# A change to a kernel

A Trainium2 kernel in raw Bass. Each change is traced through the code before it is run; then its result is given, and at the end why.

## The inputs

From the reference program:

~~~python
D_MODEL = 1024
BATCH = 1
SEQ = 1024
DEPTH = 1
DEC_BATCH = 8
DEC_SEQ = 8
PAST_LEN = 2048
PAGE_SIZE = 128
N_HEADS = 8
HEAD_DIM = 64
ATT_WIDTH = N_HEADS * HEAD_DIM
IDX_HEADS = 8
IDX_DIM = 64
TOPK_MAX = 256
Q_BLOCK = 128
HG_HEADS = 4
HG_DK = 128
HG_DV = 128
HG_QK_WIDTH = HG_HEADS * HG_DK
HG_WIDTH = HG_HEADS * HG_DV
HG_CHUNK = 64
PLE_DIM = 256
RMS_EPS = 1e-6
IN_SPLITS = (ATT_WIDTH, ATT_WIDTH, ATT_WIDTH, ATT_WIDTH, IDX_HEADS * IDX_DIM, IDX_DIM, IDX_HEADS, HG_QK_WIDTH, HG_QK_WIDTH, HG_WIDTH, HG_WIDTH, D_MODEL, D_MODEL)
N_IN = sum(IN_SPLITS)
kernel_name = "hybrid_dsa_hgrn2_gated_merge_step"
_drawn_inputs = setup_inputs
def setup_inputs(seed: int = 0) -> dict:
    key = jax.random.key(seed)
    ks = jax.random.split(key, 24)
    n_pages = PAST_LEN // PAGE_SIZE
    n_used = DEC_BATCH * n_pages
    n_phys = n_used + n_used // 4
    def nrm(k, shape, scale):
        return jax.random.normal(k, shape, jnp.float32) * scale
    perm = jax.random.permutation(ks[0], n_phys)
    page_table = perm[:n_used].reshape(DEC_BATCH, n_pages).astype(jnp.int32)
    lb_noise = nrm(ks[1], (DEPTH + 1, HG_QK_WIDTH), 0.3)
    hgrn_lb_logits = lb_noise.at[DEPTH].add(1.0)
    return {
        "x_prompt": nrm(ks[2], (BATCH, SEQ, D_MODEL), 1.0),
        "x_sample": nrm(ks[3], (DEC_BATCH, DEC_SEQ, D_MODEL), 1.0),
        "p_prompt": nrm(ks[4], (DEPTH, BATCH, SEQ, PLE_DIM), 1.0),
        "p_sample": nrm(ks[5], (DEPTH, DEC_BATCH, DEC_SEQ, PLE_DIM), 1.0),
        "cache_k": nrm(ks[6], (DEPTH, n_phys, PAGE_SIZE, N_HEADS, HEAD_DIM), 1.0),
        "cache_v": nrm(ks[7], (DEPTH, n_phys, PAGE_SIZE, N_HEADS, HEAD_DIM), 1.0),
        "cache_kidx": nrm(ks[8], (DEPTH, n_phys, PAGE_SIZE, IDX_DIM), 1.0),
        "state_hgrn": nrm(ks[9], (DEPTH, DEC_BATCH, HG_HEADS, HG_DK, HG_DV), 0.5),
        "page_table": page_table,
        "g_pre": 1.0 + nrm(ks[10], (DEPTH, D_MODEL), 0.05),
        "g_post": 1.0 + nrm(ks[11], (DEPTH, D_MODEL), 0.05),
        "w_in": nrm(ks[12], (DEPTH, D_MODEL, N_IN), D_MODEL ** -0.5),
        "hgrn_lb_logits": hgrn_lb_logits,
        "hgrn_norm_g": 1.0 + nrm(ks[13], (DEPTH, HG_DV), 0.05),
        "w_branch_a": nrm(ks[14], (DEPTH, ATT_WIDTH, D_MODEL), ATT_WIDTH ** -0.5),
        "w_branch_b": nrm(ks[15], (DEPTH, HG_WIDTH, D_MODEL), HG_WIDTH ** -0.5),
        "w_out": nrm(ks[16], (DEPTH, D_MODEL, D_MODEL), D_MODEL ** -0.5),
        "w_ple_gate": nrm(ks[17], (DEPTH, D_MODEL, D_MODEL), D_MODEL ** -0.5),
        "w_ple_proj": nrm(ks[18], (DEPTH, PLE_DIM, D_MODEL), PLE_DIM ** -0.5),
    }
def setup_inputs(seed=0):
    import zlib
    import numpy as np
    out = dict(_drawn_inputs(seed))
    spreads = {}
    factors = {}
    for name, (base, spread) in spreads.items():
        noise = np.random.default_rng([zlib.crc32(name.encode()), seed]).standard_normal(out[name].shape)
        drawn = base * np.exp(spread * noise) if base else spread * noise
        out[name] = jnp.asarray(drawn.astype(out[name].dtype))
    for name, factor in factors.items():
        out[name] = (out[name] * factor).astype(out[name].dtype)
    return out
~~~

## The kernel

This version passes the check below. Parts that the changes do not touch are left out, as marked.

~~~python
import concourse.bass as bass
from concourse import mybir
from contextlib import ExitStack
fp32 = mybir.dt.float32
bf16 = mybir.dt.bfloat16
f32r = mybir.dt.float32r
i32 = mybir.dt.int32
u8 = mybir.dt.uint8
ALU = mybir.AluOpType
ACT = mybir.ActivationFunctionType
AX = mybir.AxisListType
P = 128
D = 1024
KD = D // P
SEQ, BS, TS = 1024, 8, 8
NS = BS * TS
NT = SEQ + NS
QT = SEQ // P
TILES = QT + 1
H, HD = 8, 64
AW = H * HD
HP = AW // P
TOPK = 256
FIRST_SEL = TOPK // P
HH = 4
PAST, PAGE = 2048, 128
NPG = PAST // PAGE
SK = PAST + NS
# ... lines 29 to 32 left out
WC = 256
NW = 2
TC = 384
LEVELS = 7
# ... lines 37 to 41 left out
def hybrid_layer(nc, x_p, x_s, p_p, p_s, ck, cv, cki, st, pt, g_pre, g_post, w_in, lbl, hg_g, w_a, w_b, w_o,
                 w_pg, w_pp, y_p, y_s, k_p, v_p, ki_p, s_p, k_s, v_s, ki_s, s_s):
    with ExitStack() as ctx:
        WORDS = 53210
        base = -(-nc.sbuf_base // 64) * 64
        places = []
        def place_at(a, words):
            assert a + words <= WORDS, a + words
            pad = a % 8
            places.append(nc.alloc_sbuf_tensor_at(f"buf{len(places)}", [P, pad + words], fp32,
                                                  offset=base + 4 * (a - pad)))
# ... lines 53 to 55 left out
        def take(words):
            a = top[0]
            top[0] += words
            return place_at(a, words)
        ident = take(128)
        ones = take(128)
        LEVELM = top[0]
# ... lines 63 to 69 stand in the diff
        epst = take(1)
        hgg = take(1)
        lbl_t = take(8).rearrange("p (r h) -> p r h", r=2)
        lb = take(HH)
        omlb = take(HH)
        pt_sb = take(NPG * BS).bitcast(i32)
        ss = take(TILES)
        rs = take(TILES * 2)
        stat = take(5)
        neg_half = take(1)
        lm_f = take(P)
        def rounded(name, start, k, n):
            t = nc.alloc_sbuf_tensor_at(name, [P, k * n], f32r, offset=base + 4 * start)
            return t[:, :].rearrange("p (k n) -> p k n", k=k)
        take(-top[0] % 16)
        HN = top[0]
        take(KD * NT)
        hn_lo = rounded("hn_lo", HN, KD, NT)
        Y = top[0]
        hn_hi = rounded("hn_hi", Y, KD, NT)
        take(KD * NT)
# ... lines 91 to 93 left out
        take(4 * KD * WC)
        W0 = top[0]
        wbuf = [take(KD * WC).rearrange("p (k n) -> p k n", k=KD) for _ in range(NW)]
# ... lines 97 to 105 left out
        NXB = 6
# ... lines 107 to 116 left out
        mb_s = xm(SK // 2).bitcast(bf16)
# ... lines 118 to 140 left out
        NJ = QT - FIRST_SEL + 1
# ... lines 142 to 146 left out
        qz_at = ZS + n_isc + 2 * SK + 7 * NJ + 7
# ... lines 148 to 152 left out
        qiS = xq(HP * NS).rearrange("p (k t) -> p k t", k=HP)
        pgi = [xq(4 * 64).rearrange("p (g d) -> p g d", g=4) for _ in range(NPI)]
        xq = at(ZS + n_isc + SK + 7 * NJ)
        both = xq(2 * SK)
        junk, cums = both[:, 0:SK], both[:, SK:2 * SK]
        more = xq(SK // 2).bitcast(bf16)
        qT = at(Z)(HP * NT).rearrange("p (k t) -> p k t", k=HP)
        attT = qT
        assert HP * NT <= 5 * NT
        xq = at(ZS)
        KT = xq(HP * NT).rearrange("p (k t) -> p k t", k=HP)
        VN = xq(TILES * AW).rearrange("p (i n) -> p i n", i=TILES)
        KN = VN
        NPP, PTC = 3, 2
        xf = at(Y)
        Pp = [xf(SEQ) for _ in range(NPP)]
        PTp = [xf(SEQ).rearrange("p (j t) -> p j t", t=P) for _ in range(2)]
        KTb = [xf(HP * 512).rearrange("p (k t) -> p k t", k=HP) for _ in range(2)]
        PTs = [xf(512).rearrange("p (j t) -> p j t", j=4) for _ in range(PTC)]
        Psm = xf(SK)
        outm = xf(P)
        mx, nm, rsum, rinv = [xf(4) for _ in range(4)]
        smx, srs, (snm, sri) = xf(8), xf(2), [xf(1) for _ in range(2)]
        n_near = (Z - Y - 3 * SEQ - 2 * SEQ - 2 * HP * 512 - PTC * 512 - SK - P - 28) // AW
        near = [xf(AW) for _ in range(n_near)]
        NPB = NPG + 1
# ... lines 179 to 185 stand in the diff
        C = HH * P
        def four(a):
            return a.rearrange("p (h t) -> p h t", h=HH)
        dec, hv = KT, VN
        xg = at(HN)
        hq = xg(HH * NT).rearrange("p (k t) -> p k t", k=HH)
# ... lines 192 to 196 left out
        KdN = [four(xd(C)) for _ in range(2)]
        S = [four(xd(C)) for _ in range(2)]
# ... lines 199 to 202 left out
        G = [dec] + [None] * LEVELS
        for l in list(range(3, LEVELS + 1)) + [1, 2]:
# ... lines 205 to 207 left out
        S0 = [four(xh(C)) for _ in range(2)]
        hvm = [xh(C) for _ in range(2)]
        S1 = [four(xh(C)) for _ in range(2)]
        xs_ = at(HN)
        sg = [xs_(NT) for _ in range(2)]
        gt = [xs_(NT) for _ in range(2)]
        att_lo, att_hi = rounded("att_lo", Z, HP, NT), rounded("att_hi", Y + HH * NT, HP, NT)
        o_lo, o_hi = rounded("o_lo", Y, HH, NT), rounded("o_hi", HN + 4 * NT, HH, NT)
        NGL = 3
        xn = at(ZS + HP * NT + TILES * AW)
        gl = [xn(NT) for _ in range(NGL)]
# ... lines 219 to 223 left out
        UN = [xo(D) for _ in range(4)] + [xo2(D) for _ in range(4)] + [xp(D)]
# ... lines 225 to 230 left out
        NPT = 4
# ... lines 232 to 257 left out
        t_slots("qi", w_in, KD, O_QI, AW)
        segment("idx")
        t_slots("hv", w_in, KD, O_HV, AW)
        t_slots("ma", w_in, KD, O_MA, 3 * D // 4)
        NOVER = len(slots) - mark
        t_slots("ga", w_in, KD, O_GA, AW)
        t_slots("hg", w_in, KD, O_HG, AW)
        t_slots("hq", w_in, KD, O_HQ, AW)
        t_slots("hf", w_in, KD, O_HF, AW)
# ... lines 267 to 269 left out
        t_slots("q", w_in, KD, O_Q, AW)
        n_slots("k", w_in, O_K, AW)
        segment("qk")
        n_slots("v", w_in, O_V, AW)
        segment("v")
        SPLIT = len(units)
        for kind, mat in (("ya", w_a), ("yb", w_b)):
            for c in range(0, D, WC):
                t_slots(kind, mat, HP, c, WC, c // P)
        segment("merge")
        UO = len(units)
        for mat in (w_o, w_pg):
            for c in range(0, D, WC):
                units.append((mat, KD, c, WC))
        FREED_BY_ACT = {"ki", "q", "k", "v", "hq", "hf", "hv", "ga", "hg", "ma", "mb"}
        slab, n_slabs = {}, 0
# ... lines 286 to 291 stand in the diff
            kind = slots[n][0]
            kept_rows += [(n, "hk"), (n, "f")] if kind == "hf" else [(n, kind)]
        NK = len(kept_rows)
        SILU = ("ga", "hg", "hq")
        unit_end = {s_[2]: n for n, s_ in enumerate(slots)}
        NMS = 2 * KD
        tail_steps = [("norm", 0), ("mix", 0), ("norm", 1), ("mix", 1), ("norm", 2), ("mix", 2), ("norm", 3), ("mix", 3),
# ... lines 299 to 304 left out
        back = [slab["ga"] + k for k in range(HP)]
        gate_no = {}
        for kind, x in tail_steps:
# ... lines 308 to 479 left out
        HUGE = 3.0e38
# ... lines 481 to 508 left out
        def sem(name):
            if name not in made:
                made[name] = ctx.enter_context(nc.semaphore(name))
            return made[name]
# ... lines 513 to 522 left out
        def ring_kept(e):
            return sem(f"ring2_kept_{keeper(e)}"), kept_no[e]
        def serial(eng):
            count = {}
            def run(ins, s_, wait=True):
                count[s_.name] = count.get(s_.name, 0) + 1
                ins.then_inc(s_, 1)
                if wait:
                    eng.wait_ge(s_, count[s_.name])
# ... lines 532 to 541 stand in the diff
                c = x // 4
# ... lines 543 to 550 stand in the diff
                    run(copy(PTs[x % PTC], o), done)
                else:
                    run(copy(PTs[x % PTC][0:NS, 0, :], o[0:NS, 0, :]), done)
            elif kind == "T":
                nj = min(4, att_steps[a][0] + 1 - 4 * x)
                run(copy(PTp[a % 2][:, 4 * x:4 * x + nj, :], o.rearrange("p (j t) -> p j t", t=P)[:, 0:nj, :]), done)
            elif kind == "A":
                i, k = att_pairs[a]
                run(copy(attT[:, k, P * i:P * i + P], o[:, 0:P]), done)
            else:
                run(copy(attT[:, :, SEQ + TS * a:SEQ + TS * a + TS],
                         o[:, 0:HP * TS].rearrange("p (k q) -> p k q", k=HP)), done)
        def page_load(eng, dst, cache, b, g, s_):
            r = eng.value_load(pt_sb[0:1, b * NPG + g:b * NPG + g + 1], min_val=0, max_val=cache.shape[1] - 1)
            eng.dma_start(dst, cache[0][bass.ds(r, 1), :, :, :].rearrange("a p h d -> p (a h d)")).then_inc(s_, 16)
        def idx_load(eng, x, own, name):
# ... lines 567 to 569 left out
            if x >= NPI:
                eng.wait_ge(sem("ring_full"), idx_ring["T", x - NPI] + 1)
            for g in own[x % 2]:
                col = b * NPG + 4 * c + g
                r = eng.value_load(pt_sb[0:1, col:col + 1], min_val=0, max_val=cki.shape[1] - 1)
                eng.dma_start(pgi[x % NPI][:, g, :], cki[0][bass.ds(r, 1), :, :].rearrange("a p d -> p (a d)"))\
# ... lines 576 to 585 left out
        def _(sp):
# ... lines 587 to 591 left out
            def x_load(i):
                if i >= NXB:
                    sp.wait_ge(sem("x_turned"), i - NXB + 1)
                sp.dma_start(xt[i % NXB][0:rows_of(i), :], x_rows(i)).then_inc(sem(f"row_load{i % NXB}"), 16)
            x_load(0)
            sp.dma_start(gpre, g_pre[0:1, :].broadcast_to([P, D])).then_inc(sem("g_rows_load"), 16)
# ... lines 598 to 654 left out
            for b in range(NGB):
                sp.wait_ge(sem(f"gate_stored{b}"), 16 * len(range(b, NK, NGB)))
            for x in range(2):
                page_load(sp, kpage[x], ck, 0, x, sem(f"kpage_load{x}"))
            for n in (seg["qk"][1] - 1, seg["qk"][1] - 2):
                sp.wait_ge(*freed(n))
# ... lines 661 to 667 stand in the diff
                        continue
                    if n >= NKP:
                        sp.wait_ge(sem("ring2_full"), ring_no["K", (n - NKP) // NPG, (n - NKP) % NPG] + 1)
                    page_load(sp, kpage[n % NKP], ck, b, x, sem(f"kpage_load{n % NKP}"))
                    if n == NKP - 1:
                        for n_ in (seg["v"][1] - 1, seg["v"][1] - 2):
# ... lines 674 to 676 left out
                if (kind, x) == ("S", 0) and b >= BS - HH:
# ... lines 678 to 680 left out
            sp.wait_ge(sem("ring2_full"), ring_no["S", BS - 1, n_pch - 1] + 1)
# ... lines 682 to 684 left out
            sp.wait_ge(sem("ring2_full"), len(ring_no))
# ... lines 686 to 690 left out
            def gates_to(m):
                nonlocal ngl
                for g in range(ngl, min(m, len(back))):
                    if g >= NGL:
                        u = g - NGL + 1
                        sp.wait_ge(*((sem("att_gated"), u) if u <= HP else (sem("gate_used"), u - HP)))
# ... lines 697 to 719 left out
            sp.wait_ge(sem("merged"), NMS)
            def p_load(i):
                src = p_p[0, 0, P * i:P * i + P, :] if i < QT else p_s[0].rearrange("b t d -> (b t) d")
                sp.dma_start(ptile[i % NPT][0:rows_of(i), :], src).then_inc(sem(f"row_load{i % NPT}"), 16)
            for i in range(NPT):
                p_load(i)
            sp.dma_start(gpost, g_post[0:1, :].broadcast_to([P, D])).then_inc(sem("g_rows_load"), 16)
            units_to(UO + 3)
            for i in range(NPT, TILES):
                sp.wait_ge(sem("p_turned"), i - NPT + 1)
# ... lines 730 to 750 left out
        def _(pool):
            run = serial(pool)
            s_ = sem("consts")
            run(nc.gpsimd.memset(ident, 0.0), s_)
            run(nc.gpsimd.affine_select(out=ident, in_=ident, compare_op=ALU.not_equal, fill=1.0, base=0,
                                        pattern=[[-1, P]], channel_multiplier=1), s_)
            run(nc.gpsimd.memset(epst, EPS), sem("first_consts"))
            ns = 0
            def split_to(m):
                nonlocal ns
                for u in range(ns, min(m, len(units))):
# ... lines 762 to 766 left out
                    run(nc.gpsimd.tensor_copy(hi, raw), s_)
                    step = 2 if w == WC else kc
                    for k in range(0, kc, step):
                        ks = slice(k, k + step)
                        run(nc.gpsimd.tensor_tensor(lo[:, ks], raw[:, ks], hi[:, ks].bitcast(fp32), ALU.subtract),
                            s_ if k + step < kc else sem("w_split"))
                ns = max(ns, m)
            split_to(2)
            run(nc.gpsimd.memset(ones, 1.0), s_)
            run(nc.gpsimd.memset(neg_half, -0.5), s_)
            def mask(view, tests):
                run(nc.gpsimd.memset(view, 1.0), s_)
                for base, cm, pattern in tests:
                    run(nc.gpsimd.affine_select(out=view, in_=view, compare_op=ALU.is_ge, fill=0.0, base=base,
                                                pattern=pattern, channel_multiplier=cm), s_)
            run(nc.gpsimd.memset(q_eq, 0.0), s_)
            for d in range(-7, 8):
                run(nc.gpsimd.affine_select(out=q_eq, in_=q_eq, compare_op=ALU.not_equal, fill=1.0, base=8 * d,
                                            pattern=[[-1, NS]], channel_multiplier=1), s_)
            for k in range(HP):
                mask(head_of[32 * k:32 * k + 32].rearrange("p (h d) -> p h d", h=2),
                     [(0, 1, [[-TS, 2], [0, HD]]), (TS - 1, -1, [[TS, 2], [0, HD]])])
            run(nc.gpsimd.memset(row_of, 0.0), s_)
            for h in range(2):
                run(nc.gpsimd.affine_select(out=row_of, in_=row_of, compare_op=ALU.not_equal, fill=1.0,
# ... lines 792 to 802 stand in the diff
            for x in range(NPI):
                idx_load(pool, x, POOL_PAGES, "idx_pages_pool")
            for at_, (kind, x, part) in enumerate(mixed):
                if kind == "T":
                    idx_load(pool, x + NPI, POOL_PAGES, "idx_pages_pool")
                elif kind == "D" and (x[1], part[0]) == (0, 0):
# ... lines 809 to 814 left out
                elif kind == "I":
                    i = idx_steps[x][0]
                    if x + 1 == NI or idx_steps[x + 1][0] != i:
                        pool.wait_ge(sem("idx_summed"), x + 1)
                        v = isc_p[:, ioff[i] + P * i:ioff[i] + P * (i + 1)]
                        run(nc.gpsimd.affine_select(out=v, in_=v, compare_op=ALU.is_ge, fill=FLOOR, base=0,
                                                    pattern=[[-1, P]], channel_multiplier=1), sem("idx_masked"))
            pool.wait_ge(sem("idx_sample_kept"), 5)
            v = isc_s[0:NS, PAST:SK]
            run(nc.gpsimd.affine_select(out=v, in_=v, compare_op=ALU.is_ge, fill=FLOOR, base=0,
                                        pattern=[[-1, NS]], channel_multiplier=1), sem("idx_masked"))
            run(nc.gpsimd.affine_select(out=v.rearrange("p (b q) -> p b q", b=BS),
                                        in_=v.rearrange("p (b q) -> p b q", b=BS), compare_op=ALU.is_ge, fill=FLOOR,
                                        base=TS - 1, pattern=[[TS, BS], [0, TS]], channel_multiplier=-1),
                sem("idx_masked"))
            pool.wait_ge(sem("stored"), 16 * 2)
            for i in range(FIRST_SEL):
                v = mb_p[:, moff[i]:moff[i + 1]]
                run(nc.gpsimd.memset(v, 0.0), s_)
                run(nc.gpsimd.affine_select(out=v, in_=v, compare_op=ALU.is_ge, fill=-BIG, base=P * i,
                                            pattern=[[-1, P * (i + 1)]], channel_multiplier=1),
                    s_ if i < FIRST_SEL - 1 else sem("causal_bias"))
            n_silu = 0
            for g, (n, kind) in enumerate(kept_rows):
# ... lines 839 to 841 left out
                if kind in SILU:
                    pool.wait_ge(*freed(n))
                    run(nc.gpsimd.tensor_tensor(gb[g % NGB], gb[g % NGB], zt[n_silu % 2], ALU.mult), sem("gate_silu"))
                    n_silu += 1
            split_to(SPLIT)
            for l in range(LEVELS):
# ... lines 848 to 853 left out
                run(nc.gpsimd.affine_select(out=right, in_=right, compare_op=ALU.is_ge, fill=0.0, base=0,
                                            pattern=[[-blk, nb], [0, half]], channel_multiplier=1), s_)
                run(nc.gpsimd.affine_select(out=right, in_=right, compare_op=ALU.is_ge, fill=0.0, base=half - 1,
                                            pattern=[[blk, nb], [0, half]], channel_multiplier=-1), s_)
# ... lines 858 to 861 left out
            pool.wait_ge(sem("topk_bias"), NJ)
            pool.wait_ge(sem("ring2_full"), ring_no["K", 0, 7] + 1)
            for n in range(BS * NPG):
                if n >= NVP:
                    pool.wait_ge(sem("vpage_used"), n - NVP + 1)
                page_load(pool, vpage[n % NVP], cv, n // NPG, n % NPG, sem(f"vpage_load{n % NVP // 2}"))
            pool.wait_ge(sem("hg_decay_rows"), 16 * HH)
            for l in range(LEVELS):
                if l >= 1:
                    pool.wait_ge(sem("hg_decay"), l)
                for g in groups_at(l):
                    pool.wait_ge(sem("hg_pairs"), pair_no[l, groups[g][1] - 1] + 1)
                    kl = side(hk, g, l, False)
                    run(nc.gpsimd.tensor_tensor(kl, kl, decay(g, l, True), ALU.mult), sem("hg_keys"))
            for k in range(HP):
                pool.wait_ge(sem(f"gate_load{k % NGL}"), 16 * (k // NGL + 1))
                run(nc.gpsimd.tensor_tensor(attT[:, k, :], attT[:, k, :], gl[k % NGL], ALU.mult), sem("att_gated"))
# ... lines 879 to 905 left out
        def _(pe):
            mm = nc.tensor.matmul
# ... lines 908 to 1002 left out
            def first_turns(r):
# ... lines 1004 to 1013 left out
                else:
                    pe.wait_ge(sem("ring_free"), 3)
                    o = ring()
                    mm(o[0:NS, 0:NS], rep_h[0:H, :], wT[0:H, :], start=True, stop=True).then_inc(sem("ring_full"), 1)
            for kind, x, part in mixed:
# ... lines 1019 to 1051 left out
                elif kind == "W":
# ... lines 1053 to 1056 left out
                    pe.wait_ge(sem("smp_ring_free"), smp_no["S", x] + 1)
# ... lines 1058 to 1079 left out
            def scores_of_two(m):
# ... lines 1081 to 1084 left out
                for c in range(0, nk, 512):
                    w = min(512, nk - c)
                    if c:
                        for e in borrowed[m]:
                            pe.wait_ge(*ring_kept(e))
# ... lines 1090 to 1095 left out
            def ring2(e):
                if e in after_bias:
                    pe.wait_ge(sem("att_max"), after_bias[e])
                if before_in_bank[e]:
                    pe.wait_ge(*ring_kept(before_in_bank[e]))
                return ring_bank(e)
            pe.wait_ge(sem("topk_bias"), NJ)
            for e in plan:
# ... lines 1104 to 1106 left out
                elif kind == "T":
# ... lines 1108 to 1112 left out
                    last.then_inc(sem("ring2_full"), 1)
                elif kind == "A":
                    for t_ in (turns(2 * b), turns(2 * b + 1)):
                        for t__ in t_:
                            pe.wait_ge(*ring_kept(t__))
                    o, (i, k) = ring2(e), att_pairs[b]
                    for j in range(i + 1):
                        for h in range(2):
                            last = mm(o[64 * h:64 * h + 64, 0:P], VN[:, j, HD * (2 * k + h):HD * (2 * k + h) + HD],
                                      PTp[h][:, j, :], start=j == 0, stop=j == i, skip_group_check=True)
                    last.then_inc(sem("ring2_full"), 1)
                elif kind == "K":
                    n = b * NPG + x
                    pe.wait_ge(sem(f"kpage_load{n % NKP}"), 16 * (n // NKP + 1))
                    o = ring2(e).rearrange("p (k t) -> p k t", k=HP)
                    for k in range(HP):
                        last = tr(o[:, k, :], kpage[n % NKP][:, P * k:P * k + P], ident)
                    last.then_inc(sem("ring2_full"), 1)
                elif kind == "S":
                    c, w = chunks_s[x]
                    if x < 4:
                        for g in range(4 * x + 2, 4 * x + 4):
                            pe.wait_ge(*ring_kept(("K", b, g)))
                    if b == 0 and x == 0:
                        pe.wait_ge(sem("queries_spread"), 1)
# ... lines 1138 to 1148 stand in the diff
                    o = ring2(e).rearrange("p (j t) -> p j t", t=P)
                    for j in range(4 * x, min(4 * x + 4, NPB)):
                        w = P if j < NPG else NS
                        last = tr(o[0:w, j - 4 * x, :], Psm[:, P * j:P * j + w], ident)
                    last.then_inc(sem("ring2_full"), 1)
                elif kind == "V":
                    if b >= 1 and x == 0:
                        pe.wait_ge(sem("smp_outm"), b)
                    pe.wait_ge(*ring_kept(("P", b, x)))
                    for j in range(4 * x, min(4 * x + 4, NPB)):
# ... lines 1159 to 1161 left out
                        for k in range(HP):
                            r = P if j < NPG else NS
                            v_ = vpage[n % NVP] if j < NPG else VN[0:NS, QT, :]
                            last = mm(bank(7)[32 * k:32 * k + 32, 0:P], PTs[x % PTC][0:r, j - 4 * x, 32 * k:32 * k + 32],
                                      v_[0:r, P * k:P * k + P], start=j == 0, stop=j == NPG, skip_group_check=True)
                        last.then_inc(sem("vpage_used") if j < NPG else sem("smp_pv"), 1)
                elif kind == "O":
                    pe.wait_ge(sem("smp_outm"), b + 1)
                    mm(ring2(e)[:, 0:HP * TS], outm, row_of, start=True, stop=True).then_inc(sem("ring2_full"), 1)
            for e in latest.values():
                pe.wait_ge(*ring_kept(e))
            pe.wait_ge(sem("hg_rows"), 16 * 2 * HH)
            def pairs(l, i):
# ... lines 1175 to 1179 left out
                for h in range(HH):
                    last = mm(o[0:r, h, 0:r], hk[:, h, t], hq[:, h, t], start=True, stop=True)
# ... lines 1182 to 1232 left out
            def sample_state(b):
                pe.wait_ge(sem(f"state_load{b % 2}"), 16 * (b // 2 + 1))
                o = four(bank(0))
                for h in range(HH):
                    last = mm(o[:, h, TS * b:TS * b + TS], S0[b % 2][:, h, :],
                              hq[:, h, SEQ + TS * b:SEQ + TS * b + TS], start=False, stop=b == BS - 1,
                              skip_group_check=True)
# ... lines 1240 to 1274 left out
            pe.wait_ge(sem("att_split"), HP)
# ... lines 1276 to 1288 left out
            def done(last, n, u, s_):
                if n % TILES == TILES - 1:
                    last.then_inc(sem("unit_used"), 1)
                else:
                    last.then_inc(s_, 1)
            def high(k):
                return mix_hi[k // 4][:, k % 4, :]
            def product(o, x, wt, i, ks, w, t0=0, first=True, final=True):
                terms = [(x[0], wt[0]), (x[0], wt[1]), (x[1], wt[0])]
                steps = [(k, x_, w_) for k in ks for x_, w_ in terms]
                for m, (k, x_, w_) in enumerate(steps):
                    last = mm(o, x_(k)[:, P * i:P * i + rows_of(i)], w_[:, k, t0:t0 + w], start=first and m == 0,
# ... lines 1301 to 1304 left out
            def out_u(c, i, ks):
# ... lines 1306 to 1308 left out
                    if n >= 4:
                        pe.wait_ge(sem("u_kept"), n - 3)
                o = bank(4 + n % 4)[0:rows_of(i), 0:WC]
                final = ks[-1] == KD - 1
                last = product(o, mix_x, (w_hi[u % 2], w_lo[u % 2]), i, ks, WC, first=ks[0] == 0, final=final)
                if final:
# ... lines 1315 to 1321 stand in the diff
                for k in range(2):
                    last = tr(o[:, k, 0:r], ptile[i % NPT][0:r, P * k:P * k + P], ident[0:r, 0:r])
                last.then_inc(sem("p_turned"), 1)
            def turn_h(i):
                r = rows_of(i)
                pe.wait_ge(sem("h_ready"), i + 1)
# ... lines 1328 to 1333 left out
            def out_gate(c, i):
# ... lines 1335 to 1342 left out
                done(product(o[:, WC:2 * WC], emb_x, (wpp_hi, wpp_lo), i, range(2), WC, WC * c), n, u,
# ... lines 1344 to 1349 left out
            pe.wait_ge(sem("merged"), NMS)
# ... lines 1351 to 1372 left out
        def _(act):
# ... lines 1374 to 1382 left out
            def row_root(i):
                r = rows_of(i)
                act.wait_ge(sem(f"row_load{i % NXB}"), 16 * (i // NXB + 1))
                run(A(sq_junk[0:r, :], xt[i % NXB][0:r, :], ACT.Square, accum_out=ss[0:r, i:i + 1]), ch)
                run(A(rs[0:r, i:i + 1], ss[0:r, i:i + 1], ACT.Sqrt, scale=1.0 / D, bias=epst[0:r, :]), sem("x_root"))
# ... lines 1388 to 1442 left out
            for kind, x, part in mixed:
# ... lines 1444 to 1463 left out
                elif kind == "I":
# ... lines 1465 to 1469 left out
                    run(A(rel[x % NREL][:, 0:w], o[:, 0:w], ACT.Relu, scale=HD ** -0.5), sem("ring_free"))
# ... lines 1471 to 1488 left out
            for g, (n, kind) in enumerate(kept_rows):
# ... lines 1490 to 1499 left out
                elif kind == "hk":
                    run(A(d0, p0, ACT.Sigmoid, scale=-1.0), ch)
                    run(A(d1, p1, ACT.Sigmoid, scale=-1.0), ch)
                    run(A(gb[g % NGB], gb[g % NGB], ACT.Copy, scale=omlb[:, h:h + 1]), sem("hk_ready"))
# ... lines 1504 to 1521 left out
            for n in range(*seg["qk"]):
                if slots[n][0] == "k":
                    act.wait_ge(sem("topk_bias"), NJ)
# ... lines 1525 to 1534 left out
            for e in plan:
                kind, b, x = e
                if kind == "E":
# ... lines 1538 to 1540 left out
                    run(A(p_, p_, ACT.Exp, bias=nm[:, b % 4:b % 4 + 1], scale=-1.0,
                          accum_out=rsum[:, b % 4:b % 4 + 1]), sem("att_exp"))
                elif kind == "X":
                    act.wait_ge(sem("smp_max"), b + 1)
                    p_ = Psm[:, 0:SK // 2] if x == 0 else Psm[:, SK // 2:SK]
                    run(A(p_, p_, ACT.Exp, bias=snm, scale=-1.0, accum_out=srs[:, x:x + 1]), sem("smp_exp"))
# ... lines 1547 to 1573 left out
            def rescale(h):
# ... lines 1575 to 1579 left out
                run(A(d1, p1, ACT.Ln, scale=1.0 / P, bias=epst), sem("hn_mean"))
                run(A(gt[h % 2], gt[h % 2], ACT.Exp, scale=-0.5), sem("hn_rescale"))
# ... lines 1582 to 1592 left out
                act.wait_ge(sem("merged"), KD + blk + 1)
# ... lines 1594 to 1631 left out
        def _(dve):
# ... lines 1633 to 1641 left out
            def norm_rows(i):
# ... lines 1643 to 1645 left out
                run(V.scalar_tensor_tensor(out=x_, in0=x_, scalar=rs[0:r, TILES + i:TILES + i + 1], in1=gpre[0:r, :],
                                           op0=ALU.mult, op1=ALU.mult), sem("x_normed"))
# ... lines 1648 to 1675 left out
            run(V.tensor_scalar(omlb, lb, -1.0, 1.0, ALU.mult, ALU.add), sem("omlb_ready"))
            dve.wait_ge(sem("consts_done"), 1)
            dve.wait_ge(sem("ring_free"), 2)
            run(V.tensor_scalar(wis[:, 0:QT, :], kiN[:, 0:QT, 64:KIW], H ** -0.5, None, ALU.mult), sem("wis_ready"))
            run(V.tensor_scalar(wis[0:NS, QT, :], kiN[0:NS, QT, 64:KIW], H ** -0.5, None, ALU.mult), sem("wis_ready"))
# ... lines 1681 to 1707 left out
            for kind, x, part in mixed:
                if kind == "B":
                    spread()
                elif kind == "I":
# ... lines 1712 to 1716 left out
                    if h == 0:
                        run(V.tensor_scalar(dst, src, wis[:, i, 0:1], None, ALU.mult), sem("idx_summed"))
                    else:
                        run(V.scalar_tensor_tensor(out=dst, in0=src, scalar=wis[:, i, h:h + 1], in1=dst, op0=ALU.mult,
                                                   op1=ALU.add), sem("idx_summed"))
# ... lines 1722 to 1736 left out
            def count(op, thr):
                for j, v in enumerate(views):
                    r = v.shape[0]
                    t = 0.0 if thr is None else thr.bitcast(fp32)[0:r, j:j + 1]
                    run(V.tensor_scalar(marks[j][0:r], v, t, None, op, ALU.add, accum_out=CN[0:r, j:j + 1]), ch,
                        wait=j == NJ - 1)
# ... lines 1743 to 1756 left out
            def bias(j):
# ... lines 1758 to 1768 left out
                run(V.tensor_scalar(dst, eq, -1.0, BIG, ALU.add, ALU.mult), sem("topk_bias"))
            dve.wait_ge(sem("idx_masked"), NJ + 1)
# ... lines 1771 to 1777 left out
            for h in range(H):
                p0 = 64 * (h % 2)
                src = qT[p0:p0 + 64, h // 2, SEQ:NT].rearrange("p (b q) -> p b q", b=BS)
                run(V.tensor_copy(Qz[p0:p0 + 64, h // 2, :, h % 2, :], src), ch if h < H - 1 else sem("queries_spread"))
            dve.wait_ge(sem("causal_bias"), 1)
            dve.wait_ge(sem("unit_used"), SPLIT)
            for e in plan:
                kind, b, x = e
                if kind == "R":
# ... lines 1787 to 1789 left out
                    if b >= NPP:
                        dve.wait_ge(sem("ring2_full"), ring_no[turns(b - NPP)[-1]] + 1)
                    run(V.tensor_tensor_reduce(out=p_[:, 0:nk], in0=bank(2 * (b % 2), 2)[:, 0:nk],
                                               in1=mb_p[:, moff[i]:moff[i + 1]], scale=-1.0, scalar=HUGE,
                                               op0=ALU.add, op1=ALU.min, accum_out=nm[:, b % 4:b % 4 + 1]), sem("att_max"))
                elif kind == "N":
# ... lines 1796 to 1799 left out
                    run(V.tensor_scalar(p_, p_, rinv[:, q:q + 1], None, ALU.mult), sem("att_normed"))
                elif (kind, x) == ("X", 0):
                    run(V.tensor_reduce(snm, smx[:, 0:5], AX.X, ALU.min), sem("smp_max"))
                elif kind == "M":
# ... lines 1804 to 1807 left out
                    run(V.scalar_tensor_tensor(out=outm, in0=bank(7)[:, 0:P], scalar=sri, in1=head_of, op0=ALU.mult,
                                               op1=ALU.mult), sem("smp_outm"))
                elif e in ring_no and keeper(e) == "dve":
                    ring_copy(dve, run, V.tensor_copy, e)
            dve.wait_ge(sem("ring2_full"), len(ring_no))
            run(V.memset(S[0], 0.0), sem("hg_state_zero"))
            def decays(l):
                n = G[l + 1].shape[2]
                two = G[l][:, :, 0:2 * n].rearrange("p h (n two) -> p h n two", two=2)
                run(V.tensor_tensor(G[l + 1], two[:, :, :, 0], two[:, :, :, 1], ALU.mult), sem("hg_decay"))
            def scale(l, g):
                if l == 0:
                    t = slice(*tokens(g))
                    run(V.tensor_tensor(hq[:, :, t], hq[:, :, t], dec[:, :, t], ALU.mult), sem("hg_q"))
                else:
                    q = side(hq, g, l - 1, True)
                    run(V.tensor_tensor(q, q, decay(g, l - 1, False), ALU.mult), sem("hg_q"))
            def collect(l, i):
# ... lines 1826 to 1830 left out
                if l < 0:
                    run(V.tensor_tensor(a_, o, ident[0:r, 0:r].unsqueeze(1).broadcast_to([r, HH, r]), ALU.mult),
# ... lines 1833 to 1836 left out
                        for v in (a_, levelm[0:r, l, :, 0:r], o)]
                run(V.copy_predicated(*cols), sem("hg_pairs_kept"))
            for l in [-1] + list(range(LEVELS)):
                for g in groups_at(l):
                    for i in range(*groups[g]):
                        collect(l, i)
# ... lines 1843 to 1850 stand in the diff
                    dve.wait_ge(sem("hg_supdate"), b - 1)
                run(V.tensor_scalar(hvm[b % 2][0:NS, :], hv[0:NS, QT, :], b_of[0:NS, b:b + 1], None, ALU.mult),
                    sem("hg_values"))
            values(0)
            values(1)
            for i in range(QT):
# ... lines 1857 to 1860 left out
                for h in range(HH):
                    run(V.scalar_tensor_tensor(out=S[(i + 1) % 2][:, h, :], in0=S[i % 2][:, h, :],
                                               scalar=G[LEVELS][:, h, i:i + 1], in1=u_[:, h, :], op0=ALU.mult,
                                               op1=ALU.add), ch if h < HH - 1 else sem("hg_state"))
# ... lines 1865 to 1869 left out
                for h in range(HH):
                    run(V.scalar_tensor_tensor(out=S1[b % 2][:, h, :], in0=S0[b % 2][:, h, :],
                                               scalar=G[3][:, h, SEQ // TS + b:SEQ // TS + b + 1], in1=u_[:, h, :],
                                               op0=ALU.mult, op1=ALU.add), ch if h < HH - 1 else sem("hg_sstate"))
                if b + 2 < BS:
                    values(b + 2)
            def norm(h):
                dve.wait_ge(sem("hn_rescale"), h + 1)
                run(V.scalar_tensor_tensor(out=oT[:, h, :], in0=oT[:, h, :], scalar=hgg, in1=gt[h % 2], op0=ALU.mult,
                                           op1=ALU.mult), ch)
                g = gate_no["norm", h]
                dve.wait_ge(sem(f"gate_load{g % NGL}"), 16 * (g // NGL + 1))
                run(V.tensor_tensor(oT[:, h, :], oT[:, h, :], gl[g % NGL], ALU.mult), sem("gated"))
                run(V.memset(stat[0:1, 1:2], 0.0), sem("gate_used"))
            def mix(m):
# ... lines 1885 to 1889 left out
                for j, (p_, d_) in enumerate(t_parts(n, mixT[:, blk, :] if kind == "ya" else mt)):
                    run(V.tensor_tensor(d_, p_, g_parts[j][1], ALU.mult), free_sem["dve", n % 2] if j else ch)
# ... lines 1892 to 1894 left out
                run(V.memset(stat[0:1, 1:2], 0.0), sem("merged"))
# ... lines 1896 to 1922 left out
            for i in range(TILES):
                r = rows_of(i)
                dve.wait_ge(sem("u_squares"), i + 1)
                run(V.tensor_reduce(gsum[0:r, i:i + 1], gss[0:r, 4 * i:4 * i + 4], AX.X, ALU.add), sem("out_mean"))
# ... lines 1927 to 1933 left out
                run(V.tensor_tensor(h, h, xr[i % 2][0:r, :], ALU.add), sem("h_ready"))
            h_low(TILES - 3)
            for c in range(4):
                for i in range(TILES):
                    n, r = TILES * c + i, rows_of(i)
                    dve.wait_ge(sem("out_sig"), n + 1)
                    s_, y = sgo[n % 2][0:r, :], UN[i][0:r, WC * c:WC * c + WC]
                    run(V.tensor_tensor(s_, bank(4 + n % 4)[0:r, WC:2 * WC], s_, ALU.mult), ch)
                    run(V.tensor_tensor(y, y, s_, ALU.add), sem("out_y"))
# ... lines 1943 to 1965 left out
~~~

## The check

Each version is built for the chip and then run in the instruction-level simulator with its race detector on. The run must end, and the outputs must be finite and agree with the reference within bounds. A version can fail by a data race, a semaphore race, a deadlock, NaN or inf, wrong values, a read of memory that it has not written, or a refusal by the build. The simulator fills memory that was never written with NaN and refuses most reads of bytes that still belong to an earlier tile.

## Change 1, to the kernel above

~~~diff
--- before.py
+++ after.py
@@ -63,7 +63,6 @@
         levelm = take(1024).bitcast(u8).rearrange("p (l h t) -> p l h t", l=8, h=HH)
         head_of = take(P)
         row_of = take(HP * TS)
-        sel_b = take(BS * P // 2).bitcast(bf16).rearrange("p (b k h q) -> p b k h q", b=BS, k=HP, h=4)
         q_eq = take(64)
         rep_h = take(64)
         b_of = take(8)
@@ -179,7 +178,9 @@
         xk, xv = at(Z + HP * NT), at(ZS + HP * NT + TILES * AW)
         NKP = 8
         kpage = [xk(AW) for _ in range(2)] + near[:NKP - 2]
-        vpage = near[NKP - 2:] + [xv(AW) for _ in range(4)]
+        vpage = near[NKP - 2:] + [xv(AW) for _ in range(2)]
+        bias_s = [v.bitcast(bf16) for v in [xv(AW // 2) for _ in range(4)]]
+        bias_new = xf(BS * NS // 2).bitcast(bf16).rearrange("p (b w) -> p b w", b=BS)
         NVP = len(vpage)
         assert 4 * NKP <= 4 * NPG and NVP >= 8 and NVP % 2 == 0
         Qz = at(WORDS - HP * BS * 32)(HP * BS * 32).rearrange("p (k b h q) -> p k b h q", k=HP, b=BS, h=4)
@@ -286,6 +287,7 @@
         for kind, n in (("ga", HP), ("hg", HP), ("ma", KD), ("mb", KD), ("hq", HH), ("hk", HH), ("f", HH), ("hv", HH)):
             slab[kind] = n_slabs
             n_slabs += n
+        bias_d = nc.dram_tensor("bias_scratch", (NS, SK), bf16, kind="Internal").ap()
         gates_d = nc.dram_tensor("gates_scratch", (n_slabs, P, NT), fp32, kind="Internal").ap()
         kept_rows = []
         for n in range(*seg["gates"]):
@@ -532,10 +534,15 @@
             return run
         def raw_free(u):
             return sem("w_split"), u + 1
+        def rows_loaded(j):
+            return len(range(j, TILES, NXB))
+        def bias_rows(b, c, w):
+            return bias_d[TS * b:TS * b + TS, c:c + w].unsqueeze(0).broadcast_to([P // TS, TS, w])
         def ring_bank(e):
             return bank(ring_bank_no[e])
         def ring_copy(eng, run, copy, e):
             kind, a, x = e
+            b = a
             o, done = ring_bank(e), ring_kept(e)[0]
             eng.wait_ge(sem("ring2_full"), ring_no[e] + 1)
             if kind == "K":
@@ -543,8 +550,11 @@
                 run(copy(KTb[c % 2][:, :, P * (x % 4):P * (x % 4) + P], o.rearrange("p (k t) -> p k t", k=HP)), done)
             elif kind == "S":
                 c, w = chunks_s[x]
-                run(nc.vector.tensor_scalar(Psm[:, c:c + w], o[:, 0:w], -1.0, HUGE, ALU.mult, ALU.min,
-                                            accum_out=smx[:, x:x + 1]), done)
+                j = x if x < 4 else 4
+                eng.wait_ge(sem(f"row_load{j}"), 16 * (rows_loaded(j) + (b + 1 if x < 4 else BS)))
+                sb = bias_s[j][:, 0:w] if x < 4 else bias_new[:, b, :]
+                run(nc.vector.tensor_tensor_reduce(out=Psm[:, c:c + w], in0=o[:, 0:w], in1=sb, scale=-1.0, scalar=HUGE,
+                                                   op0=ALU.add, op1=ALU.min, accum_out=smx[:, x:x + 1]), done)
             elif kind == "P":
                 o = o.rearrange("p (j t) -> p j t", t=P)
                 if x < n_pch - 1:
@@ -661,7 +671,19 @@
             store(k_p[0, 0].rearrange("(i p) h d -> p i (h d)", p=P), KN[:, 0:QT, :])
             store(k_s[0].rearrange("b t h d -> (b t) (h d)"), KN[0:NS, QT, :])
             sp.wait_ge(sem("unit_used"), SPLIT)
+            sp.wait_ge(sem("topk_bias"), NJ)
+            sp.dma_start(bias_d, mb_s[0:NS, :]).then_inc(sem("row_load5"), 16)
+            sp.wait_ge(sem("row_load5"), 16 * (rows_loaded(5) + 1))
+            for b in range(BS):
+                sp.dma_start(bias_new[:, b, :], bias_rows(b, PAST, NS))\
+                  .then_inc(sem("row_load4"), 16)
             for kind, b, x in smp_plan:
+                if kind == "K" and x % 4 == 0:
+                    j = x // 4
+                    if b:
+                        sp.wait_ge(*ring_kept(("S", b - 1, j)))
+                    sp.dma_start(bias_s[j], bias_rows(b, 512 * j, 512))\
+                      .then_inc(sem(f"row_load{j}"), 16)
                 if kind == "K":
                     n = b * NPG + x
                     if n < 2:
@@ -792,11 +814,6 @@
                                             base=-TS * h, pattern=[[-32, HP], [-1, TS]], channel_multiplier=1), s_)
             mask(b_of[0:NS], [(0, 1, [[-8, BS]]), (7, -1, [[8, BS]])])
             mask(rep_h[0:H], [(0, -8, [[1, NS]]), (7, 8, [[-1, NS]])])
-            run(nc.gpsimd.memset(sel_b[0:NS], 0.0), s_)
-            for h in range(2):
-                run(nc.gpsimd.affine_select(out=sel_b[0:NS, :, :, h, :], in_=sel_b[0:NS, :, :, h, :],
-                                            compare_op=ALU.not_equal, fill=1.0, base=0,
-                                            pattern=[[-TS, BS], [0, HP], [-1, TS]], channel_multiplier=1), s_)
             run(nc.gpsimd.memset(stat[0:1, 4:5], 0.0), sem("consts_done"))
             split_to(seg_unit["gates"] + 1)
             pool.wait_ge(sem("small_load"), 16 * 4)
@@ -1138,11 +1155,9 @@
                     o = ring2(e)
                     for k in range(HP):
                         keys = KTb[x % 2][:, k, :] if x < 4 else KT[:, k, SEQ:NT]
-                        mm(o[32 * k:32 * k + 32, 0:w], Qz[:, k, b, :, :].rearrange("p h q -> p (h q)"), keys,
-                           start=True, stop=False, skip_group_check=True)
-                    mm(o[:, 0:w], sel_b[0:NS, b, :, :, :].rearrange("p k h q -> p (k h q)"),
-                       mb_s[0:NS, c:c + w], start=False, stop=True, skip_group_check=True)\
-                        .then_inc(sem("ring2_full"), 1)
+                        last = mm(o[32 * k:32 * k + 32, 0:w], Qz[:, k, b, :, :].rearrange("p h q -> p (h q)"), keys,
+                                  start=True, stop=True, skip_group_check=True)
+                    last.then_inc(sem("ring2_full"), 1)
                 elif kind == "P":
                     if x in (0, 2):
                         pe.wait_ge(sem("smp_exp"), 2 * b + 1 + x // 2)
@@ -1315,7 +1330,7 @@
                     done(last, n, u, sem("u_full"))
             def turn_p_rows(i):
                 r = rows_of(i)
-                pe.wait_ge(sem(f"row_load{i % NPT}"), 16 * (len(range(i % NPT, TILES, NXB)) + i // NPT + 1))
+                pe.wait_ge(sem(f"row_load{i % NPT}"), 16 * (rows_loaded(i % NPT) + BS + i // NPT + 1))
                 if i >= 2:
                     pe.wait_ge(sem("p_split"), i - 1)
                 o = bank(i % 2).rearrange("p (k t) -> p k t", k=4)
@@ -1843,8 +1858,8 @@
                     if l < 0 and g == 0:
                         dve.wait_ge(sem("hg_decay_rows"), 16 * HH)
                     scale(l + 1, g)
-                if 0 <= l + 1 < LEVELS:
-                    decays(l + 1)
+                    if l >= 0 and g == 1:
+                        decays(l)
             dve.wait_ge(sem("hv_kept"), TILES)
             def values(b):
                 if b >= 2:
~~~

### Trace

1. The hunks in order.
 - `sel_b` goes: 8·128/2 = 512 words, so every later `take` moves down 512.
 - `vpage` takes two `xv` slots instead of four. `bias_s` is four bf16 tiles of 512, and `bias_new` is 256 words taken from `xf`.
 - `bias_d` is new DRAM, (64, 2112) bf16.
 - `rows_loaded`, `bias_rows` and `b = a` are added. The S keep becomes a `tensor_tensor_reduce` that waits on `row_load{j}`.
 - SP stores `mb_s`, loads `bias_new` eight times and loads `bias_s[j]` ahead of each K with x % 4 == 0.
 - Pool loses the `sel_b` fill.
 - The PE S step loses its bias matmul.
 - `turn_p_rows` waits for BS more loads.
 - `decays` moves from the end of each l into g == 1 of the same l, with argument l.

2. Space. The old `xv` took 4·512 = 2048 words; the new one takes 2·512 + 4·256 = 2048, the same range. `bias_new` follows `near` in `xf`. The words subtracted for the other tiles are 3072+2048+4096+1024+2112+128+28 = 12508, and 16+8+2+2 = 28 matches the small tiles. The printed takes from Y are 8704 + 8192 + 4096 = 20992. The line setting Z is left out; if Z follows `wbuf`, `n_near` = 8484//512 = 16, remainder 292, and 256 fits. An 8-slot `near` would have given old NVP = 6 and failed the assert, which supports 16. NVP goes from 14 to 12, even and at least 8. Places tied to WORDS stay, and the rest only moves away from them.

3. Does any `sel_b` reader survive? The only printed one is the removed matmul. `serial` counts its own increments, so dropping three on "consts" shifts no printed wait; `consts_done` is still incremented once.

4. Row mapping. The PSUM partition is 32k + 8h + q. `bias_rows` yields 16 copies of 8 rows, so partition 8c + q receives row 8b + q for every k and h. For h = 0 and 1 that is what `sel_b` selected. For h = 2 and 3 the old bias was 0 and now it is the mask. Only h % 2 is written with queries in the printed code, and `head_of` masks the result. The mask leaves selected keys at 0, so the row minimum stays sensible and the exponentials finite.

5. Arithmetic. The old form is -(s+bias), with op1 min and HUGE. The new `tensor_tensor_reduce` has scale -1, op0 add and op1 min with scalar HUGE, the same form as the R step. There, in0 is PSUM and in1 is `mb_p`. Here in0 is one bank and in1 is SBUF, so there is one PSUM tensor input, as the Trainium skill's PSUM page requires. Widths: x = 0..3 have 512; x = 4 covers 2048..2112, w = 64, and `bias_new[:, b, :]` has 64.

6. PE S step. Each of four matmuls writes partitions 32k..32k+31 with start and stop. The PSUM page says `first_mm` clears per bank × quadrant, so one k cannot clear another's bits, and no later accumulation follows. `ring2_full` rides on the k = 3 matmul; the tensor page says matmuls complete in program order.

7. DRAM round trip. SP waits `topk_bias` NJ, which follows DVE's mask writes, then stores `mb_s[0:NS, :]`. `rows_loaded(5)` = 1 (row 5), so the wait is 32 on `row_load5` before any `bias_d` read. The DMA page says the full increment means the data has landed, so this read-after-write is ordered.

8. Semaphore counts. `rows_loaded`: 2, 2, 2, 1, 1, 1 for j = 0..5. For j = 0, b = 0, DVE waits 16·3 = 48; b = 4 gives 112; b = 7 gives 160. Only one bias load per j is in flight, because the next waits for `ring_kept(("S", b-1, j))`, which comes after DVE's wait for the previous one. `row_load4` has eight in flight, yet every DVE wait on it asks for 16·9 = 144, the full total, so no partial mix meets it. The DMA page's warning about two DMAs sharing a semaphore concerns partial counts.

9. Do later loads break? The p loads use `row_load0..3`. For i = 0: 2+8+0+1 = 11. For i = 5 (j = 1): 2+8+1+1 = 12. For i = 8 (j = 0): 2+8+2+1 = 13, equal to 2 x rows, 8 biases and p rows 0, 4, 8. Whether left-out tail code uses `row_load4` or `row_load5` is not printed.

10. Could SP block PE? Before K(b, 4j), SP waits for S(b-1, j) to be kept. That S needs pages of b-1, j of which were issued at least a dozen K loads earlier if the plan runs in b order; the plan is not printed. DVE's wait for bias (b, j) needs a load issued before K(b, 4j), and S(b, j) cannot fill without those pages. `bias_new` precedes the loop. At b = 0 the bias load precedes the `n < 2` continue, so it is not skipped. No cycle appears.

11. Reuse of bytes. First writes to `bias_s` come after `topk_bias` NJ and `unit_used` SPLIT; the former is also the vpage loader's condition for this range. `bias_new` lies in the tail of the former weight buffer under the layout of step 2. SP has seen all SPLIT units used, so splits and matmuls have finished there. Overwrites between b are gated by the S keep. At the end, `gl` covers `bias_s`; its function is defined after SP's `ring2_full >= len(ring_no)`. The final O needs M, X, then the DVE S keeps, so those reads have ended. Loads right after the last S fill are left out; `dec` lies on KT, which PE alone reads for S, and the new tiles are not on KT.

12. Page slots. Pool's wait uses n - NVP + 1 and load semaphores use n % NVP // 2, giving 6 pairs. Page 12 goes to slot 0 after one use; page 127 goes to slot 7. The last partial round has 8 pages, all pairs complete. PE's wait is left out.

13. The `decays` move. Before, l = -1..5 gave decays(0..6); now l = 0..6 with g == 1 gives decays(0..6) too. Pool at l waits `hg_decay >= l`: for l = 1, decays(0) comes in DVE's l = 0, group 1. The collects before it need level-0 pairs, hence level -1 work, not Pool level 1. For l = 6, decays(5) comes in DVE's l = 5, which needs pair work using Pool keys up to level 4. There is no cycle.

14. Are the values present? In DVE's loop l, `scale(l+1, g)` uses `decay(g, l, False)`. Pool's wait shows the key form needs at most G[l]. G[l] comes from decays(l-1) in loop l-1, already finished; the query form is left out but is the sibling of the key form. G[LEVELS] is produced at l = 6 before the state loop. If group 1 were absent at some level, that level's `decays` would be missing; `groups_at` is left out. Sample blocks stop at 8 tokens, so a last sample group is the natural one to drop, not group 1.

15. DMA form. The destination is [128, w] and the source [16, 8, w]; element counts match and order agrees. The DMA page speaks of the slowest dims of both sides separately and of leading broadcasts as legal, k = 16. Whether the builder insists on equal shapes is not shown. All operands are bf16, so HWDGE needs no cast.

16. Weighing. The riskiest new access is DVE's read of `bias_s[j]`, closed by `16 * (rows_loaded(j) + b + 1)` together with SP's wait on the previous S keep. The remaining doubts are a shape refusal, a hidden `groups_at`, and hidden users of `row_load4/5`. None is supported by a printed line, so the forecast is a pass.

Verdict before the run: it passes the check (chance of passing: 74 in 100).

### Result

The version passed the check. It also gave the right result on a Trainium2 chip.

## Why change 1 passed

A near version failed with a data race:

~~~text
RaceCondition: Single-core race (core 0)
READ(buf159_236) without proper synchronization with prior op WRITE(buf159_236) that updates row_load0 to 176, but this READ only waited on row_load0 >= 160. The prior op is SDMA packets on HWDGE queue of SP (qSPDynamicHW) engines 0,1,2,3,4,5,6,7,8,9,10,11,12,13,14,15 (#405 on engine 0).
Prior Instruction I-3665 :  SP DMACopy wait:S[merged]>=16 out=[dt.float32@buf159_236_set:[[256, 128], [1, 256]]] in=[dt.float32@in_p_prompt_dram_set:[[256, 128], [1, 256]]] queue=qSPDynamicHW mode=Copy oob_is_err=True cce_op=AluOpType.bypass single_packet=False ant_dge_precooked=True  update:S[row_load0]+=16
[cut]
~~~

From that version to this one:

~~~diff
--- before.py
+++ after.py
@@ -1331,5 +1331,5 @@
             def turn_p_rows(i):
                 r = rows_of(i)
-                pe.wait_ge(sem(f"row_load{i % NPT}"), 16 * (len(range(i % NPT, TILES, NXB)) + i // NPT + 1))
+                pe.wait_ge(sem(f"row_load{i % NPT}"), 16 * (rows_loaded(i % NPT) + BS + i // NPT + 1))
                 if i >= 2:
                     pe.wait_ge(sem("p_split"), i - 1)
~~~

The weak place is the reuse of `row_load0` to `row_load3` for x rows, then mask rows, then p rows. For j = 0, two x loads, eight mask loads and p row 0 bring `row_load0` to 16·(2 + 8 + 0 + 1) = 176. The passing `turn_p_rows` waits for that through `rows_loaded(i % NPT) + BS + i // NPT + 1`.

The near version lacks `BS`, so for row 0 it waits for 16·(2 + 0 + 1) = 48, a value reached long before. Its message names the p-row load (source `in_p_prompt`) that takes `row_load0` to 176 and a READ of that buffer covered only to 160. That 160 is likely DVE's mask wait at b = 7, 16·(2 + 8), inherited through earlier waits. The message prints no reader; it is likely the transpose of `ptile[0]`.

The mask side holds because SP waits for `ring_kept(("S", b - 1, j))` before reloading `bias_s[j]`, and DVE waits for the full count before reading.

The deciding rule is in the DMA page: only the full increment means that the data has landed. The message applies it to the count.

The trace in hindsight. The forecast was right. Step 9 decided the risk that the near run shows: its 11 for row 0 is 176, the message's value. Steps 7 and 8 close the mask loads. Step 2 rested on the left-out line that sets Z, step 10 on the unprinted plan, step 12 on PE's hidden page wait, and step 14 on `groups_at` and the query form of `decay`. The pass settles the builder's acceptance of the broadcast DMA, the presence of group 1, and hidden users of `row_load4` and `row_load5` as far as this program goes.

To carry over. When a change adds DMA increments to a semaphore that later loads reuse, recount every later wait on it: a wait left at the old total is met by the new loads before its own data lands.
